# Gate/up weight sums of the feed-forward: operands taken from SBUF instead of DRAM, and the Scalar, Vector and GpSimd orders around them rearranged

A Trainium2 kernel in raw Bass, reviewed for correctness before it was run.

## The reference

~~~python
import jax, jax.numpy as jnp
from jax import lax
import numpy as np
D_MODEL = 1024
BATCH = 1
SEQ = 512
DEPTH = 1
DEC_BATCH = 1
DEC_SEQ = 32
PAST_LEN = 256
CHUNK = 64
EPS = 1e-6
NEG = -1e30
N_HEADS_A = 16
N_KV_A = 4
GROUP_A = N_HEADS_A // N_KV_A
HEAD_DIM_A = D_MODEL // N_HEADS_A
WINDOW = 128
WIN_CHUNKS = WINDOW // CHUNK
BAND = (WIN_CHUNKS + 1) * CHUNK
N_HEADS_B = 4
DV_B = D_MODEL // N_HEADS_B
DK_B = DV_B // 2
GATE_RANK = 16
GATE_TAU = 16.0
GLA_BLOCK = 16
D_FF = (((8 * D_MODEL + 2) // 3 + 255) // 256) * 256
WA_Q = N_HEADS_A * HEAD_DIM_A
WA_KV = N_KV_A * HEAD_DIM_A
WB_K = N_HEADS_B * DK_B
WB_V = N_HEADS_B * DV_B
SPLIT_SIZES = (WA_Q, WA_KV, WA_KV, WB_K, WB_K, WB_V, WB_V, GATE_RANK, D_MODEL, D_MODEL)
SPLIT_POINTS = tuple(int(v) for v in np.cumsum(SPLIT_SIZES)[:-1])
P_IN = int(sum(SPLIT_SIZES))
kernel_name = "hybrid_swa_sink_gla_stream_step"
def _rmsnorm(x, g):
    xf = x.astype(jnp.float32)
    y = xf * lax.rsqrt(jnp.mean(xf * xf, axis=-1, keepdims=True) + EPS)
    return (y * g.astype(jnp.float32)).astype(x.dtype)
def _alibi_slopes():
    return 2.0 ** (-8.0 * jnp.arange(1, N_HEADS_A + 1, dtype=jnp.float32) / N_HEADS_A)
def _alibi_band_bias(qpos, kpos):
    qc = qpos // CHUNK
    kc = kpos // CHUNK
    ok = ((kpos[:, None, :] >= 0) & (kc[:, None, :] <= qc[:, :, None])
          & (kc[:, None, :] >= qc[:, :, None] - WIN_CHUNKS))
    dist = jnp.abs(qpos[:, :, None] - kpos[:, None, :]).astype(jnp.float32)
    slopes = _alibi_slopes().reshape(N_KV_A, GROUP_A)
    bias = -slopes[None, :, :, None, None] * dist[:, None, None]
    return jnp.where(ok[:, None, None], bias, NEG)
def _band(x):
    B, T = x.shape[:2]
    nC = T // CHUNK
    xp = jnp.pad(x, ((0, 0), (WINDOW, 0), (0, 0), (0, 0)))
    xc = xp.reshape(B, nC + WIN_CHUNKS, CHUNK, *x.shape[2:])
    return jnp.concatenate([xc[:, j:j + nC] for j in range(WIN_CHUNKS + 1)], axis=2)
def _sink_attend(q, k, v, bias, sinks):
    s = jnp.einsum('bnqhgd,bnkhd->bnhgqk', q, k).astype(jnp.float32) * (HEAD_DIM_A ** -0.5) + bias
    sink = sinks.astype(jnp.float32).reshape(N_KV_A, GROUP_A)[None, None, :, :, None, None]
    m = jnp.maximum(jnp.max(s, axis=-1, keepdims=True), sink)
    p = jnp.exp(s - m)
    p = p / (jnp.sum(p, axis=-1, keepdims=True) + jnp.exp(sink - m))
    return jnp.einsum('bnhgqk,bnkhd->bnqhgd', p.astype(v.dtype), v)
def _gla(q, k, v, log_a, s0):
    B, T = q.shape[:2]
    nb = -(-T // GLA_BLOCK)
    pad = nb * GLA_BLOCK - T
    padf = lambda a: jnp.pad(a, ((0, 0), (0, pad), (0, 0), (0, 0)))
    blk = lambda a: padf(a).reshape(B, nb, GLA_BLOCK, *a.shape[2:]).astype(jnp.float32)
    qb, kb, vb, gb = blk(q), blk(k), blk(v), blk(log_a)
    cum = jnp.cumsum(gb, axis=2)
    last = cum[:, :, -1:]
    q_in = qb * jnp.exp(cum)
    k_in = kb * jnp.exp(-cum)
    k_out = kb * jnp.exp(last - cum)
    causal = jnp.tril(jnp.ones((GLA_BLOCK, GLA_BLOCK), jnp.float32))
    att = jnp.einsum('bnthd,bnshd->bnhts', q_in, k_in) * causal
    o_intra = jnp.einsum('bnhts,bnshv->bnthv', att, vb)
    dec = jnp.exp(last[:, :, 0])
    def step(S, xs):
        q_i, k_o, v_i, d_i = xs
        o = jnp.einsum('bthd,bhdv->bthv', q_i, S)
        S = S * d_i[..., None] + jnp.einsum('bshd,bshv->bhdv', k_o, v_i)
        return S, o
    xs = (jnp.moveaxis(q_in, 1, 0), jnp.moveaxis(k_out, 1, 0), jnp.moveaxis(vb, 1, 0), jnp.moveaxis(dec, 1, 0))
    S_T, o_inter = lax.scan(step, s0.astype(jnp.float32), xs)
    o = o_intra + jnp.moveaxis(o_inter, 0, 1)
    o = o.reshape(B, nb * GLA_BLOCK, *o.shape[3:])[:, :T]
    return o.astype(v.dtype), S_T
def _mix_projections(h, w_in, w_a2, b_a, g_q, g_k):
    B, T, _ = h.shape
    qa, ka, va, qb, kb, vb, rb, a1, ga, gb = jnp.split(h @ w_in, SPLIT_POINTS, axis=-1)
    qa = _rmsnorm(qa.reshape(B, T, N_HEADS_A, HEAD_DIM_A), g_q)
    ka = _rmsnorm(ka.reshape(B, T, N_KV_A, HEAD_DIM_A), g_k)
    va = va.reshape(B, T, N_KV_A, HEAD_DIM_A)
    qb = qb.reshape(B, T, N_HEADS_B, DK_B) * (DK_B ** -0.5)
    kb = kb.reshape(B, T, N_HEADS_B, DK_B)
    vb = vb.reshape(B, T, N_HEADS_B, DV_B)
    z = (a1 @ w_a2 + b_a).astype(jnp.float32)
    log_a = (jax.nn.log_sigmoid(z) / GATE_TAU).reshape(B, T, N_HEADS_B, DK_B)
    return qa, ka, va, qb, kb, vb, log_a, rb, ga, gb
def _merge(x, oa, ob, rb, ga, gb, g_ob, w_out):
    B, T, _ = x.shape
    ob = _rmsnorm(ob, g_ob).reshape(B, T, D_MODEL) * jax.nn.silu(rb)
    m = jax.nn.sigmoid(ga) * oa + jax.nn.sigmoid(gb) * ob
    return x + m @ w_out
def _ffn(x, g, w_gate, w_up, w_down):
    h = _rmsnorm(x, g)
    return x + (jax.nn.silu(h @ w_gate) * (h @ w_up)) @ w_down
def setup_inputs(seed: int = 0) -> dict:
    key = jax.random.key(seed)
    ks = jax.random.split(key, 20)
    nrm = lambda k, shape, s: jax.random.normal(k, shape, jnp.float32) * s
    L = min(WINDOW, PAST_LEN)
    return {
        "x_prompt": nrm(ks[0], (BATCH, SEQ, D_MODEL), 1.0),
        "x_sample": nrm(ks[1], (DEC_BATCH, DEC_SEQ, D_MODEL), 1.0),
        "cache_swa_k": nrm(ks[2], (DEPTH, DEC_BATCH, L, N_KV_A, HEAD_DIM_A), 1.0),
        "cache_swa_v": nrm(ks[3], (DEPTH, DEC_BATCH, L, N_KV_A, HEAD_DIM_A), 1.0),
        "state_gla": nrm(ks[4], (DEPTH, DEC_BATCH, N_HEADS_B, DK_B, DV_B), 0.5),
        "w_in": nrm(ks[5], (DEPTH, D_MODEL, P_IN), D_MODEL ** -0.5),
        "w_a2": nrm(ks[6], (DEPTH, GATE_RANK, WB_K), GATE_RANK ** -0.5),
        "b_a": nrm(ks[7], (DEPTH, WB_K), 0.1),
        "g_q": 1.0 + nrm(ks[8], (DEPTH, HEAD_DIM_A), 0.02),
        "g_k": 1.0 + nrm(ks[9], (DEPTH, HEAD_DIM_A), 0.02),
        "sinks": nrm(ks[10], (DEPTH, N_HEADS_A), 0.5),
        "g_ob": 1.0 + nrm(ks[11], (DEPTH, DV_B), 0.02),
        "w_out": nrm(ks[12], (DEPTH, D_MODEL, D_MODEL), D_MODEL ** -0.5),
        "g_mix": 1.0 + nrm(ks[13], (DEPTH, D_MODEL), 0.02),
        "g_ffn": 1.0 + nrm(ks[14], (DEPTH, D_MODEL), 0.02),
        "w_gate": nrm(ks[15], (DEPTH, D_MODEL, D_FF), D_MODEL ** -0.5),
        "w_up": nrm(ks[16], (DEPTH, D_MODEL, D_FF), D_MODEL ** -0.5),
        "w_down": nrm(ks[17], (DEPTH, D_FF, D_MODEL), D_FF ** -0.5),
    }
def reference(x_prompt, x_sample, cache_swa_k, cache_swa_v, state_gla, w_in, w_a2, b_a,
              g_q, g_k, sinks, g_ob, w_out, g_mix, g_ffn, w_gate, w_up, w_down):
    B, T, _ = x_prompt.shape
    nC = T // CHUNK
    qpos_p = jnp.arange(T, dtype=jnp.int32).reshape(nC, CHUNK)
    kpos_p = (jnp.arange(nC, dtype=jnp.int32)[:, None] * CHUNK - WINDOW
              + jnp.arange(BAND, dtype=jnp.int32)[None, :])
    bias_p = _alibi_band_bias(qpos_p, kpos_p)
    x = x_prompt
    pk, pv, ps = [], [], []
    for l in range(DEPTH):
        h = _rmsnorm(x, g_mix[l])
        qa, ka, va, qb, kb, vb, log_a, rb, ga, gb = _mix_projections(h, w_in[l], w_a2[l], b_a[l], g_q[l], g_k[l])
        oa = _sink_attend(qa.reshape(B, nC, CHUNK, N_KV_A, GROUP_A, HEAD_DIM_A),
                          _band(ka), _band(va), bias_p, sinks[l]).reshape(B, T, D_MODEL)
        ob, s_new = _gla(qb, kb, vb, log_a, jnp.zeros((B, N_HEADS_B, DK_B, DV_B), jnp.float32))
        x = _merge(x, oa, ob, rb, ga, gb, g_ob[l], w_out[l])
        x = _ffn(x, g_ffn[l], w_gate[l], w_up[l], w_down[l])
        pk.append(ka[:, T - WINDOW:])
        pv.append(va[:, T - WINDOW:])
        ps.append(s_new)
    y_prompt = x
    Bd, Tq, _ = x_sample.shape
    L = cache_swa_k.shape[2]
    qpos_s = (PAST_LEN + jnp.arange(Tq, dtype=jnp.int32))[None]
    kpos_s = (PAST_LEN - L + jnp.arange(L + Tq, dtype=jnp.int32))[None]
    bias_s = _alibi_band_bias(qpos_s, kpos_s)
    x = x_sample
    sk, sv, ss = [], [], []
    for l in range(DEPTH):
        h = _rmsnorm(x, g_mix[l])
        qa, ka, va, qb, kb, vb, log_a, rb, ga, gb = _mix_projections(h, w_in[l], w_a2[l], b_a[l], g_q[l], g_k[l])
        k_all = jnp.concatenate([cache_swa_k[l].astype(ka.dtype), ka], axis=1)[:, None]
        v_all = jnp.concatenate([cache_swa_v[l].astype(va.dtype), va], axis=1)[:, None]
        oa = _sink_attend(qa.reshape(Bd, 1, Tq, N_KV_A, GROUP_A, HEAD_DIM_A),
                          k_all, v_all, bias_s, sinks[l]).reshape(Bd, Tq, D_MODEL)
        ob, s_new = _gla(qb, kb, vb, log_a, state_gla[l])
        x = _merge(x, oa, ob, rb, ga, gb, g_ob[l], w_out[l])
        x = _ffn(x, g_ffn[l], w_gate[l], w_up[l], w_down[l])
        sk.append(ka)
        sv.append(va)
        ss.append(s_new)
    y_sample = x
    return (y_prompt, y_sample, jnp.stack(pk), jnp.stack(pv), jnp.stack(ps),
            jnp.stack(sk), jnp.stack(sv), jnp.stack(ss))
_drawn_inputs = setup_inputs
def setup_inputs(seed=0):
    import zlib
    import numpy as np
    out = dict(_drawn_inputs(seed))
    spreads = {}
    factors = {'g_q': 40.533, 'sinks': 200.0, 'g_ob': 8.0, 'g_ffn': 4.048}
    for name, (base, spread) in spreads.items():
        noise = np.random.default_rng([zlib.crc32(name.encode()), seed]).standard_normal(out[name].shape)
        drawn = base * np.exp(spread * noise) if base else spread * noise
        out[name] = __import__('jax').numpy.asarray(drawn.astype(out[name].dtype))
    for name, factor in factors.items():
        out[name] = (out[name] * factor).astype(out[name].dtype)
    return out
~~~

## The kernel before

This version passed the check below.

Parts that the change does not touch are left out, as marked.

~~~python
from contextlib import ExitStack
import numpy as np
import concourse.bass as bass
from concourse import mybir
F32 = mybir.dt.float32
F32R = mybir.dt.float32r
ALU = mybir.AluOpType
ACT = mybir.ActivationFunctionType
P = 128
D = 1024
SEQ = 512
DEC = 32
T = SEQ + DEC
TH = T // 2
KC = D // P
EPS = 1e-6
NEG = -1e30
HEADS_A, KV_A, HD = 16, 4, 64
CHUNK, WINDOW = 64, 128
HEADS_B, DK, DV = 4, 128, 256
RANK = 16
TAU = 16.0
O_QA, O_KA, O_VA = 0, 1024, 1280
O_QB, O_KB, O_VB, O_RB = 1536, 2048, 2560, 3584
O_A1, O_GA, O_GB = 4608, 4624, 5648
RING = 4
LN_EXP, EXP_TANH = "natural_log_exp_and_others", "exp_and_others"
TOK = [(j * P, P) for j in range(SEQ // P)] + [(SEQ, DEC)]
NJ = len(TOK)
SJ = NJ - 1
ROWS_ACT, ROWS_DVE = (0, 2, 4), (1, 3)
SCALE_ACT, SCALE_DVE = (0, 2), (1, 3, 4)
# ... lines 33 to 44 left out
IN_TILES = input_tiles()
N_IN = len(IN_TILES)
TILE_OF = {(kind, i): n for n, (kind, i, _) in enumerate(IN_TILES)}
OUT0 = N_IN
FF_GROUPS = [8, 8, 6]
# ... lines 50 to 55 left out
N_TILES = _n
N_SMALL = 7
USES = [2 if kind in ("vB", "vA", "kA", "qA") else 1 for kind, _, _ in IN_TILES]
USES += [1] * (N_TILES - N_IN)
PAIRS = [(g, GU0[g] + 2 * i) for g, m in enumerate(FF_GROUPS) for i in range(m)]
FIRST = [sum(FF_GROUPS[:g]) for g in range(len(FF_GROUPS))]
PAIR_OF = {}
# ... lines 63 to 65 left out
HK = KC // 2
POST_TILES = [n for n in range(N_IN) if USES[n] == 2]
# ... lines 68 to 71 left out
GH = HEADS_A // KV_A
UNITS = [(g, j) for g in range(KV_A) for j in range(NJ)]
NU = len(UNITS)
NB = 2
LAG = 2
UNIT0 = TILE_OF["ga", 1]
EARLY = 2
SOON = 5
KEYS_OUT = TILE_OF["qA", 2]
# ... lines 81 to 84 left out
GLA_INPUTS = [4 * h + (4 if h else 3) for h in range(HEADS_B)]
GLA_FINISH = [n + (2 if h == HEADS_B - 1 else 1) for h, n in enumerate(GLA_INPUTS)]
# ... lines 87 to 93 left out
NORMS = norm_order()
# ... lines 95 to 99 left out
def mixer_program(nc, x_prompt, x_sample, cache_k, cache_v, state, w_in, w_a2, b_a, g_q, g_k, sinks,
                  g_ob, w_out, g_mix, g_ffn, w_gate, w_up, w_down,
                  y_prompt, y_sample, nk_p, nv_p, ns_p, nk_s, nv_s, ns_s):
    with ExitStack() as ctx:
        def sem(name):
            return ctx.enter_context(nc.semaphore(name))
        def tensor(where, name, shape, dt=F32):
            return where.enter_context(nc.sbuf_tensor(name, shape, dt))
# ... lines 108 to 124 left out
        G_MIX, G_FFN, B_A, G_OB, G_Q, G_K = 0, 8, 16, 20, 22, 23
# ... lines 126 to 145 left out
        CB = tensor(gla, "CB", [P, HEADS_B, NJ, P + 1])
# ... lines 147 to 149 left out
        S = tensor(gla, "S", [P, 3, DV])
# ... lines 151 to 217 left out
        G = [ctx.enter_context(nc.psum_tensor(f"G{s}", [P, 2 * 512], F32)) for s in range(2)]
        X = [ctx.enter_context(nc.psum_tensor(f"X{s}", [P, 2 * 512], F32)) for s in range(2)]
        XB = [X[b // 2][:, 512 * (b % 2):512 * (b % 2) + 512] for b in range(4)]
        TURNED = [X[0], X[1], G[1]]
        BANKS = [[G[1][:, 0:TH], G[1][:, 512:512 + TH], G[0][:, 0:TH], G[0][:, 512:512 + TH]],
# ... lines 223 to 285 left out
        gb_used = sem("gb_used")
        m_ok = sem("m_ok")
        m_hi_ok = sem("m_hi_ok")
        m_lo_ok = sem("m_lo_ok")
        xt_done = sem("xt_done")
        xt_ok = sem("xt_ok")
        x2_sq = sem("x2_sq")
        x2_sum = sem("x2_sum")
        x2_ssq = sem("x2_ssq")
        f_in = sem("f_in")
        f_hi_ok = sem("f_hi_ok")
        f_ok = sem("f_ok")
        in_xcol = [sem("in_xcol0"), sem("in_xcol1")]
        fin_ok = sem("fin_ok")
        x_added = sem("x_added")
        in_s1 = [sem("in_s1_0"), sem("in_s1_1")]
        s1_ok = [sem("s1_ok0"), sem("s1_ok1")]
        s2_ok = [sem("s2_ok0"), sem("s2_ok1")]
        s3_ok = [sem("s3_ok0"), sem("s3_ok1")]
        s4_ok = sem("s4_ok")
        neg_ok = sem("neg_ok")
        neg4_ok = sem("neg4_ok")
        pair_hi = sem("pair_hi")
        pair_lo = sem("pair_lo")
        c4_hi_ok = sem("c4_hi_ok")
        c4_lo_ok = sem("c4_lo_ok")
        prod_done = sem("prod_done")
        p1_ok = sem("p1_ok")
        evicted = sem("evicted")
        gate_ok = sem("gate_ok")
        silu_ok = sem("silu_ok")
# ... lines 317 to 321 left out
        y_out = [sem("y_out0"), sem("y_out1")]
        def raw_free(eng, n):
            before = n - RING
            if before in PAIR_OF:
                q = PAIR_OF[before]
                eng.wait_ge(pair_lo, 3 * q + (1 if PAIRS[q][1] == before else 2))
                if PAIRS[q][1] == before:
                    eng.wait_ge(neg4_ok, q + 1)
            else:
# ... lines 331 to 333 left out
        def _(sp):
            def load_rows(js):
                for j in js:
                    t0, nt = TOK[j]
                    src = x_sample[0] if j == SJ else x_prompt[0, t0:t0 + nt, :]
                    sp.dma_start(xtok[0:nt, j, :], src).then_inc(in_x[j], 16)
            def twice(g):
                return g.unsqueeze(1).broadcast_to([1, 2, HD])
            load_rows(range(NJ))
            for dst, src in [
                    (prow[G_MIX:G_MIX + 8, :], g_mix[0].rearrange("(r n) -> r n", n=P)),
                    (prow[G_FFN:G_FFN + 8, :], g_ffn[0].rearrange("(r n) -> r n", n=P)),
# ... lines 346 to 349 left out
                    (srow[:, :], sinks)]:
                sp.dma_start(dst, src).then_inc(in_small, 16)
            for n, (_kind, _i, runs) in enumerate(IN_TILES):
                if n == 1:
                    sp.wait_ge(in_small, 16 * N_SMALL)
                    sp.wait_ge(in_x[SJ], 16)
                if n >= RING:
                    raw_free(sp, n)
                at = 0
                for col, width in runs:
                    src = w_in[0, :, col:col + width].rearrange("(k p) n -> p k n", p=P)
                    sp.dma_start(wraw[:, n % RING, :, at:at + width], src).then_inc(
                        wload[n % RING], 32 // len(runs))
                    at += width
                if n == RING - 1:
                    for dst, src in [(wa2[:, :], w_a2[0]),
                                     (kc_tok[:, :], cache_k[0, 0].rearrange("t h d -> t (h d)")),
                                     (vc[:, :], cache_v[0, 0].rearrange("t h d -> t (h d)")),
                                     (Sin[:, :, :], state[0, 0].rearrange("h k v -> k h v"))]:
                        sp.dma_start(dst, src).then_inc(in_caches, 16)
            def weights(n, w, row0, kc, col):
                raw_free(sp, n)
                src = w[0, row0:row0 + kc * P, col:col + P].rearrange("(k p) n -> p k n", p=P)
                sp.dma_start(wraw[:, n % RING, 0:kc, :], src).then_inc(wload[n % RING], 32)
            def up_weights(q, n, col):
                raw_free(sp, n)
                src = w_up[0, :, col:col + P].rearrange("(k p) n -> p k n", p=P)
                sp.dma_start(wraw[:, n % RING, HK:KC, :], src[:, HK:KC, :]).then_inc(wload[n % RING], 32)
                if q >= 2:
                    sp.wait_ge(pair_lo, 3 * (q - 1))
                sp.dma_start(csum[q % 2][:, 0], src[:, 0:HK, :]).then_inc(in_s1[q % 2], 16)
            def residual(i):
                if i >= 2:
                    sp.wait_ge(xt_done, i - 1)
                c = slice(i * P, (i + 1) * P)
                sp.dma_start(xcol[:, i % 2, 0:SJ, :], x_prompt[0, :, c].rearrange("(j p) n -> p j n", p=P))\
                    .then_inc(in_xcol[i % 2], 16)
                sp.dma_start(xcol[0:DEC, i % 2, SJ, :], x_sample[0, :, c]).then_inc(in_xcol[i % 2], 16)
            for i in range(RING):
                weights(OUT0 + i, w_out, 0, KC, i * P)
            sp.wait_ge(gb_used, KC)
            sp.wait_ge(qk_done, NU)
            residual(0)
            residual(1)
            for i in range(RING, KC):
                weights(OUT0 + i, w_out, 0, KC, i * P)
                residual(i - 2)
            for g, m in enumerate(FF_GROUPS):
                for i in range(m):
                    c = (FIRST[g] + i) * P
                    weights(GU0[g] + 2 * i, w_gate, 0, KC, c)
                    up_weights(FIRST[g] + i, GU0[g] + 2 * i + 1, c)
                    if g == 0 and i < 2:
                        residual(KC - 2 + i)
                for i in range(KC):
                    weights(DN0[g] + i, w_down, FIRST[g] * P, m, i * P)
        @block.gpsimd
        def _(pool):
            pool.memset(ident[:, :], 0.0).then_inc(pool_step, 1)
            pool.memset(cmask[:, :], 1.0).then_inc(pool_step, 1)
            pool.wait_ge(pool_step, 2)
            pool.affine_select(out=ident[:, :], in_=ident[:, :], compare_op=ALU.not_equal, fill=1.0,
                               base=0, pattern=[[-1, P]], channel_multiplier=1).then_inc(const_pool, 1)
            pool.iota(dist[:, :], pattern=[[-1, 2 * P]], base=P, channel_multiplier=1,
                      allow_small_or_imprecise_dtypes=True).then_inc(const_pool, 1)
            pool.affine_select(out=cmask[:, :], in_=cmask[:, :], compare_op=ALU.is_ge, fill=0.0,
                               base=0, pattern=[[1, P]], channel_multiplier=-1).then_inc(pool_step, 1)
            pool.wait_ge(pool_step, 3)
            cm = cmask[:, :].rearrange("p (b n) -> p b n", b=4)
            pool.affine_select(out=cm, in_=cm, compare_op=ALU.is_ge, fill=0.0, base=0,
                               pattern=[[-32, 4], [0, 32]], channel_multiplier=1).then_inc(const_pool, 1)
            def low_part(slot):
                pool.tensor_tensor(w_lo[:, slot, :, :], wraw[:, slot, :, :],
                                   w_hi[:, slot, :, :].bitcast(F32), ALU.subtract).then_inc(w_split, 1)
            def add_up(dst, q, half, done):
                g, _ = PAIRS[q]
                src = w_up[0, half * HK * P:(half + 1) * HK * P, q * P:(q + 1) * P]
                pool.dma_start(dst, src.rearrange("(k p) n -> p k n", p=P), accum_op=ALU.add).then_inc(done, 16)
            def first_sums(q):
                _, n = PAIRS[q]
                pool.wait_ge(in_s1[q % 2], 16 * (q // 2 + 1))
                add_up(csum[q % 2][:, 0], q, 1, s1_ok[q % 2])
                pool.wait_ge(neg_ok, 2 * q + 1)
                add_up(wraw[:, (n + 1) % RING, 0:HK, :], q, 0, s3_ok[q % 2])
                pool.wait_ge(neg_ok, 2 * q + 2)
                pool.wait_ge(s1_ok[q % 2], 16 * (q // 2 + 1))
                pool.dma_start(csum[q % 2][:, 1], csum[q % 2][:, 0], accum_op=ALU.add).then_inc(s2_ok[q % 2], 16)
            def last_sum(q):
                pool.wait_ge(neg4_ok, q + 1)
                pool.wait_ge(s2_ok[q % 2], 16 * (q // 2 + 1))
                pool.dma_start(csum4[:, :, :], csum[q % 2][:, 1], accum_op=ALU.add).then_inc(s4_ok, 16)
            def lows(ns):
                for n in ns:
                    pool.wait_ge(hi_done, gemms(n + 1))
                    low_part(n % RING)
            lows(range(GU0[0]))
            for g, m in enumerate(FF_GROUPS):
                q0 = FIRST[g]
                first_sums(q0)
                last_sum(q0)
                first_sums(q0 + 1)
                for q in range(q0, q0 + m):
                    if q + 1 < q0 + m:
                        last_sum(q + 1)
                    if q + 2 < q0 + m:
                        first_sums(q + 2)
                lows(range(DN0[g], DN0[g] + KC))
        @block.tensor
        def _(pe):
            def chunk(slot, ps, kc, last, b_hi, b_lo):
                for b in range(2):
                    cols = slice(b * TH, (b + 1) * TH)
                    o = ps[:, 512 * b:512 * b + TH]
                    pe.matmul(o, w_hi[:, slot, kc, :], b_hi[:, kc, cols], start=(kc == 0), stop=False)
                    pe.matmul(o, w_hi[:, slot, kc, :], b_lo[:, kc, cols], start=False, stop=False)
                    mm = pe.matmul(o, w_lo[:, slot, kc, :], b_hi[:, kc, cols], start=False, stop=(kc == last))
                return mm
            pe.wait_ge(const_pool, 1)
            pe.wait_ge(const_dve, 1)
            pe.wait_ge(in_small, 16 * N_SMALL)
            pe.transpose(G[0][:, 0:24], prow[:, :], ident[0:24, 0:24])
# ... lines 471 to 701 left out
            def gate_up(q):
# ... lines 703 to 713 left out
                elif q == FIRST[g]:
                    for r in range(2):
                        pe.wait_ge(set_free[(n + r) % 2], uses_before(n + r))
                pe.wait_ge(pair_lo, 3 * q + 1)
                product(b1, w_hi[:, r0, k1], w_lo[:, r0, k1], fa_hi[:, :, 0], fa_lo[:, :, 0],
                        ready=now(0))
                pe.wait_ge(pair_lo, 3 * q + 3)
                product(b5, c_hi[s][:, 0], c_lo[s][:, 0], fa_hi[:, :, 1], fa_lo[:, :, 1])
                if q == 0:
# ... lines 723 to 742 left out
            for g, m in enumerate(FF_GROUPS):
                for q in range(FIRST[g], FIRST[g] + m):
                    gate_up(q)
                for i in range(KC):
                    n = DN0[g] + i
                    pe.wait_ge(w_split, gemms(n + 1))
                    pe.wait_ge(set_free[n % 2], uses_before(n))
                    if i < 2:
                        pe.wait_ge(evicted, 6 * (FIRST[g] + m - 1))
                    for kc in range(m):
                        if i == 0:
                            pe.wait_ge(mid_ok, FIRST[g] + kc + 1)
                        mm = chunk(n % RING, G[n % 2], kc, m - 1, h_hi, h_lo)
                    mm.then_inc(gemm_done, 1)
                    if g == len(FF_GROUPS) - 1:
                        if i == 0:
                            pe.wait_ge(evicted, 6 * len(PAIRS))
                        if i >= 1:
                            turn_rows(i - 1)
            turn_rows(KC - 1)
        @block.scalar
        def _(act):
            steps = [0]
            def link(ins):
                steps[0] += 1
                ins.then_inc(act_step, 1)
                act.wait_ge(act_step, steps[0])
            def high_part(n):
                act.wait_ge(wload[n % RING], 32 * (n // RING + 1))
                before = n - RING
                if before in PAIR_OF:
                    act.wait_ge(prod_done, 7 * (PAIR_OF[before] + 1))
                elif before >= 0:
                    act.wait_ge(gemm_done, gemms(before + 1))
                act.activation(w_hi[:, n % RING, :, :], wraw[:, n % RING, :, :], ACT.Copy)\
                    .then_inc(pair_hi if n in PAIR_OF else hi_done, 1)
            def negatives(q):
                _, n = PAIRS[q]
                act.wait_ge(wload[n % RING], 32 * (n // RING + 1))
                raw_free(act, n + 1)
                act.activation(wraw[:, (n + 1) % RING, 0:HK, :], wraw[:, n % RING, 0:HK, :], ACT.Copy, scale=-1.0)\
                    .then_inc(neg_ok, 1)
                if q >= 2:
                    act.wait_ge(pair_lo, 3 * (q - 1))
                act.activation(csum[q % 2][:, 1], wraw[:, n % RING, 0:HK, :], ACT.Copy, scale=-1.0)\
                    .then_inc(neg_ok, 1)
            def last_negative(q):
                _, n = PAIRS[q]
                if q >= 1:
                    act.wait_ge(c4_lo_ok, q)
                act.activation(csum4[:, :, :], wraw[:, n % RING, HK:KC, :], ACT.Copy, scale=-1.0)\
                    .then_inc(neg4_ok, 1)
            def up_high_part(q):
                act.wait_ge(s3_ok[q % 2], 16 * (q // 2 + 1))
                high_part(PAIRS[q][1] + 1)
            def sums_high_part(q):
                act.wait_ge(s2_ok[q % 2], 16 * (q // 2 + 1))
                if q >= 2:
                    act.wait_ge(prod_done, 7 * (q - 1))
                act.activation(c_hi[q % 2][:, :], csum[q % 2][:, :], ACT.Copy).then_inc(pair_hi, 1)
            def last_sum_high_part(q):
                act.wait_ge(s4_ok, 16 * (q + 1))
                if q >= 1:
                    act.wait_ge(prod_done, 7 * q)
                act.activation(c4_hi[:, :, :], csum4[:, :, :], ACT.Copy).then_inc(c4_hi_ok, 1)
            act.preload_act_table_set(LN_EXP)
            act.wait_ge(const_dve, 3)
# ... lines 810 to 817 left out
            act.wait_ge(x_sums, len(ROWS_DVE))
            link(act.activation(rs[:, 0:NJ], rv[:, 0:NJ], ACT.Ln, scale=1.0 / D, bias=eps[:, :]))
            act.activation(rt[:, 0:NJ], rs[:, 0:NJ], ACT.Exp, scale=-0.5).then_inc(r_ok, 1)
            high_part(0)
            act.wait_ge(x_root, 1)
# ... lines 823 to 828 left out
            for c in range(KC):
# ... lines 830 to 832 left out
                act.activation(h_hi[:, c, :], TURNED[c % 3][:, 0:T], ACT.Copy,
                               scale=param[:, G_MIX + c:G_MIX + c + 1]).then_inc(h_hi_ok, 1)
            high_part(3)
            def gate_logs(h):
# ... lines 837 to 846 left out
            def gla_exps(h, part):
                if part == 0:
                    if h >= 2:
                        act.wait_ge(gla_state, h - 1)
                    act.wait_ge(cum_ok, HEADS_B)
                    act.activation(dec[:, h % 2, :], CB[:, h, :, P], ACT.Exp, scale=1.0 / TAU).then_inc(e_ok, 1)
                    act.wait_ge(d_ok, 5 * h + 1)
                    act.activation(tB[:, 0:T], tA[:, 0:T], ACT.Exp, scale=1.0 / TAU).then_inc(e_ok, 1)
                    act.activation(tC[:, 0:T], tA[:, 0:T], ACT.Exp, scale=-1.0 / TAU).then_inc(e_ok, 1)
                elif part == 1:
                    act.wait_ge(d_ok, 5 * h + 2)
                    act.activation(tB[:, 0:SEQ], tA[:, 0:SEQ], ACT.Exp, scale=1.0 / TAU).then_inc(e_ok, 1)
                    act.wait_ge(d_ok, 5 * h + 3)
                    act.activation(tC[:, 0:SEQ], tA[:, 0:SEQ], ACT.Exp, scale=1.0 / TAU).then_inc(e_ok, 1)
                else:
                    act.wait_ge(d_ok, 5 * h + 4)
                    act.activation(tB[:, 0:T], tA[:, 0:T], ACT.Exp, scale=1.0 / TAU).then_inc(e_ok, 1)
                    act.wait_ge(d_ok, 5 * h + 5)
                    act.activation(tC[:, :].rearrange("p (c n) -> p c n", n=P), CB[:, h, :, 1:P + 1],
                                   ACT.Exp, scale=1.0 / TAU).then_inc(e_ok, 1)
            def gla_copy_keys(h):
                act.wait_ge(gla_att, h + 1)
                link(act.activation(kot[:, 0:4, :], XB[3].rearrange("p (c n) -> p c n", c=4), ACT.Copy))
                act.activation(kot[0:DEC, SJ, :], XB[2][0:DEC, P:2 * P], ACT.Copy).then_inc(gla_kot, 1)
            def gla_copy_out(h):
                act.wait_ge(gla_out, h + 1)
# ... lines 873 to 879 left out
            def root():
                link(act.activation(rs[:, :], rv[:, :], ACT.Ln))
                act.activation(rt[:, :], rs[:, :], ACT.Exp, scale=-0.5).then_inc(r_ok, 1)
            def free_raw(n):
                last = [m for m in POST_TILES if m < n and m % 2 == n % 2]
# ... lines 885 to 888 left out
            def read_out(n):
# ... lines 890 to 893 left out
                if kind == "a1":
                    act.activation(h2(a1T[:, :]), ps[0:RANK], ACT.Copy).then_inc(set_free[s], 1)
                elif kind in ("kB", "qB"):
                    if i >= 2:
                        act.wait_ge(gla_out, i - 1)
                    dst = (kT if kind == "kB" else qT)[:, i % 2, :]
                    act.activation(h2(dst), ps, ACT.Copy,
                                   scale=1.0 if kind == "kB" else float(DK) ** -0.5).then_inc(set_free[s], 1)
                elif kind in ("vB", "vA"):
                    free_raw(n)
                    act.activation(h2(raw[:, s, :]), ps, ACT.Copy).then_inc(set_free[s], 1)
                elif kind in ("kA", "qA"):
                    free_raw(n)
                    act.wait_ge(gla_ssq, sum(gla_tile(h, 2) < n for h in range(HEADS_B)))
                    link(act.activation(h2(sq[:, s, :]), ps, ACT.Square))
                    g = G_K if kind == "kA" else G_Q
                    act.activation(h2(raw[:, s, :]), ps, ACT.Copy, scale=param[:, g:g + 1]).then_inc(set_free[s], 1)
                elif kind == "ga":
                    if i == 0:
                        act.wait_ge(gla_norm, HEADS_B)
                        for r in range(2):
                            act.wait_ge(s_out[r], 32 * HEADS_B // 2)
                    act.activation(h2(gaT[:, i, :]), ps, ACT.Tanh, scale=0.5).then_inc(set_free[s], 1)
                elif kind == "rb":
                    if i >= 1:
                        act.wait_ge(set_free[s], uses_before(n))
                    act.activation(h2(th[:, 0, :]), ps, ACT.Tanh, scale=0.5).then_inc(tanh_ok, 1)
                elif kind == "gb":
                    if i >= 1:
                        act.wait_ge(gb_used, i)
                    act.activation(h2(th[:, 1, :]), ps, ACT.Tanh, scale=0.5).then_inc(set_free[s], 1)
            def keys_out():
                act.wait_ge(kt_done, 1)
                link(act.activation(kout[:, 0, :], XB[0][:, 0:2 * P], ACT.Copy))
                link(act.activation(kcT[:, :, :], XB[2][:, 0:2 * P].rearrange("p (u n) -> p u n", u=2), ACT.Copy))
                act.activation(kout[0:DEC, 1, :], XB[1][0:DEC, 0:2 * P], ACT.Copy).then_inc(kt_out, 1)
                act.wait_ge(kt_out, 1)
                act.dma_start(nk_p[0, 0].rearrange("t h d -> t (h d)"), kout[:, 0, :]).then_inc(out_sem, 16)
                act.dma_start(nk_s[0, 0].rearrange("t h d -> t (h d)"), kout[0:DEC, 1, :]).then_inc(out_sem, 16)
                for dst, src in ((kST, kAT), (kcS, kcT)):
                    act.dma_start(dst[0:HD, :, :], src[HD:P, :, :]).then_inc(k_swapped, 16)
                    act.dma_start(dst[HD:P, :, :], src[0:HD, :, :]).then_inc(k_swapped, 16)
                for i in range(2):
                    n = TILE_OF["vA", i]
# ... lines 938 to 952 left out
            def unit_copy(u, a):
# ... lines 954 to 958 left out
                if j < SJ and lo == 0:
                    act.activation(probT[:, a, :, :, :], src, ACT.Copy).then_inc(pt_copied, 1)
                    return
                for kt in range(lo // P, 2):
# ... lines 963 to 971 left out
            def merged_high_part(i):
                act.wait_ge(m_ok, i + 1)
                dst = e_hi if i < EARLY else h_hi
                act.activation(dst[:, i, :], obT[:, i, :], ACT.Copy).then_inc(m_hi_ok, 1)
            for n in range(N_IN):
                for h in range(HEADS_B):
# ... lines 978 to 1023 left out
            for i in range(KC):
                n = OUT0 + i
                act.wait_ge(xt_done, i + 1)
                if i >= 2:
                    act.wait_ge(set_free[n % 2], uses_before(n))
                act.activation(xTi[:, i % 2, :], X[0][:, 0:T], ACT.Copy).then_inc(xt_ok, 1)
                act.wait_ge(fin_ok, i + 1)
                dst, src = (fa_hi[:, i], fin[:, 0:2]) if i < HK else (fb_hi[:, i - HK], fin[:, :])
                act.activation(dst, src, ACT.Copy).then_inc(f_hi_ok, 1)
                if i >= 2:
                    act.wait_ge(x2_sum, i - 1)
                act.activation(sq[:, i % 2, :], x2T[:, i, :], ACT.Square).then_inc(x2_sq, 1)
                if n + RING < GU0[0]:
                    high_part(n + RING)
                if i == KC - 4:
                    negatives(0)
                    last_negative(0)
                if i == KC - 2:
                    high_part(GU0[0])
                    up_high_part(0)
                    sums_high_part(0)
                    negatives(1)
            act.preload_act_table_set(LN_EXP)
# ... lines 1047 to 1049 left out
            def gate_tanh(q):
                act.wait_ge(gate_ok, q + 1)
                if q >= 1:
                    act.wait_ge(mid_ok, q)
                act.activation(tn, sg, ACT.Tanh, scale=0.5).then_inc(silu_ok, 1)
            def copy_p1(q):
                act.wait_ge(prod_done, 7 * q + 1)
                if q >= 1:
                    act.wait_ge(evicted, 6 * (q - 1) + 1)
                act.activation(p1[:, :], BANKS[q % 2][0], ACT.Copy).then_inc(p1_ok, 1)
            def mid_high_part(q):
                g, _ = PAIRS[q]
                act.wait_ge(fa_ok, q + 1)
                if q == FIRST[g] and g >= 1:
                    act.wait_ge(gemm_done, gemms(DN0[g - 1] + KC))
                act.activation(h_hi[:, q - FIRST[g], :], tn, ACT.Copy).then_inc(mid_hi_ok, 1)
            for g, m in enumerate(FF_GROUPS):
                for q in range(FIRST[g], FIRST[g] + m):
                    last_sum_high_part(q)
                    if q > FIRST[g]:
                        gate_tanh(q - 1)
                    copy_p1(q)
                    if q + 1 < FIRST[g] + m:
                        high_part(PAIRS[q + 1][1])
                        up_high_part(q + 1)
                    else:
                        high_part(DN0[g])
                        high_part(DN0[g] + 1)
                    if q > FIRST[g]:
                        mid_high_part(q - 1)
                    if q + 1 < FIRST[g] + m:
                        last_negative(q + 1)
                        sums_high_part(q + 1)
                    if q + 2 < FIRST[g] + m:
                        negatives(q + 2)
                gate_tanh(FIRST[g] + m - 1)
                mid_high_part(FIRST[g] + m - 1)
                if g == len(FF_GROUPS) - 1:
                    break
                for i in range(2, KC):
                    high_part(DN0[g] + i)
                q = FIRST[g + 1]
                negatives(q)
                last_negative(q)
                high_part(PAIRS[q][1])
                up_high_part(q)
                sums_high_part(q)
                negatives(q + 1)
            def rows_out(i):
                act.wait_ge(yt_done, i + 1)
                if i >= 2:
                    act.wait_ge(y_out[i % 2], 32 * (i // 2))
                link(act.activation(ytok[:, i % 2, 0:4, :], X[i % 2][:, 0:SEQ].rearrange("p (j n) -> p j n", n=P),
                                    ACT.Copy))
                act.activation(ytok[0:DEC, i % 2, SJ, :], X[i % 2][0:DEC, SEQ:SEQ + P], ACT.Copy).then_inc(y_ok, 1)
                act.wait_ge(y_ok, i + 1)
                c = slice(i * P, (i + 1) * P)
# ... lines 1107 to 1109 left out
            for i in range(2, KC):
                high_part(DN0[-1] + i)
                if i >= RING:
                    rows_out(i - RING)
# ... lines 1114 to 1119 left out
        def _(dve):
            steps = [0]
            def link(ins):
                steps[0] += 1
                ins.then_inc(dve_step, 1)
                dve.wait_ge(dve_step, steps[0])
            def refine(x, r, t, done=None):
                link(dve.scalar_tensor_tensor(out=t, in0=x, scalar=-0.5, in1=r, op0=ALU.mult, op1=ALU.mult))
                link(dve.tensor_tensor(t, t, r, ALU.mult))
# ... lines 1129 to 1131 left out
                else:
                    ins.then_inc(done, 1)
            dve.memset(ones[:, :], 1.0).then_inc(const_dve, 1)
            dve.memset(rv[:, 0:NJ], 1.0).then_inc(const_dve, 1)
# ... lines 1136 to 1254 left out
            def gla_states(h):
# ... lines 1256 to 1264 left out
                dve.scalar_tensor_tensor(out=Ssmp[:, h % 2, :], in0=Sin[:, h, :], scalar=dec[:, h % 2, SJ:SJ + 1],
                                         in1=XB[3][:, 0:DV], op0=ALU.mult, op1=ALU.add).then_inc(gla_state, 1)
            def mean_square(ps, scale, read):
                dve.tensor_scalar(h2(rv[:, :]), halves(ps), scale, EPS, ALU.mult, ALU.add).then_inc(*read)
            def gla_add(h):
                dve.wait_ge(gla_sq, h + 1)
# ... lines 1271 to 1283 left out
            def second_use(n):
# ... lines 1285 to 1287 left out
                if kind in ("vB", "vA"):
                    dst = vB[:, (i // 2) % 2] if kind == "vB" else vA
                    f = slice((i % 2) * P, (i % 2) * P + P)
                    link(dve.tensor_copy(dst[:, 0:4, f], ps[:, 0:SEQ].rearrange("p (j n) -> p j n", n=P)))
                    dve.tensor_copy(dst[0:DEC, SJ, f], ps[0:DEC, SEQ:SEQ + P]).then_inc(set_free[s], 1)
                else:
                    mean_square(ps, 1.0 / HD, (set_free[s], 1))
# ... lines 1295 to 1299 left out
                    dst = kAT if kind == "kA" else qAT
                    dve.tensor_tensor(dst[:, i, :], raw[:, s, :], rt[:, :], ALU.mult).then_inc(norm_done, 1)
            def biases(pair):
                if pair == 0:
# ... lines 1304 to 1448 left out
            def low_parts(q, k):
# ... lines 1450 to 1454 left out
                else:
                    lo, raw_w, hi = c_lo[q % 2][:, :], csum[q % 2][:, :], c_hi[q % 2][:, :]
                dve.tensor_tensor(lo, raw_w, hi.bitcast(F32), ALU.subtract).then_inc(pair_lo, 1)
            def last_sum_low_part(q):
                dve.wait_ge(c4_hi_ok, q + 1)
                dve.tensor_tensor(c4_lo[:, :, :], csum4[:, :, :], c4_hi[:, :, :].bitcast(F32), ALU.subtract)\
# ... lines 1461 to 1466 left out
            def evict_7(q):
# ... lines 1468 to 1472 left out
                dve.tensor_tensor(up[:, TH:T], b5, up[:, TH:T], ALU.add).then_inc(evicted, 1)
            def evict_2(q):
                dve.wait_ge(prod_done, 7 * q + 5)
                dve.tensor_tensor(sg[:, 0:TH], BANKS[q % 2][0], rt[:, 0:TH], ALU.mult).then_inc(evicted, 1)
            def evict_4(q):
                dve.wait_ge(prod_done, 7 * q + 6)
                dve.tensor_tensor(up[:, 0:TH], BANKS[q % 2][3], u2[:, :], ALU.add).then_inc(evicted, 1)
# ... lines 1480 to 1488 left out
            def mid_low_part(q):
                i = q - FIRST[PAIRS[q][0]]
                dve.wait_ge(mid_hi_ok, q + 1)
                dve.tensor_tensor(h_lo[:, i, :], tn, h_hi[:, i, :].bitcast(F32), ALU.subtract).then_inc(mid_ok, 1)
# ... lines 1493 to 1502 left out
                f_low_part(i)
                add_squares(i)
                if i == KC - 2:
                    for part in range(3):
                        low_parts(0, part)
            k = len(NORMS)
            dve.wait_ge(x2_ssq, 1)
            mean_square(X[1], 1.0 / D, (norm_done, 1))
            dve.wait_ge(norm_done, k + 1)
            dve.wait_ge(r_ok, k + 2)
            refine(rv[:, :], rt[:, :], rs[:, :])
            link(dve.tensor_scalar(rv[:, :], rt[:, :], 0.5, None, ALU.mult))
            for g, m in enumerate(FF_GROUPS):
                for q in range(FIRST[g], FIRST[g] + m):
                    more = q + 1 < FIRST[g] + m
                    last_sum_low_part(q)
                    if q > FIRST[g]:
                        gated(q - 1)
                    if more:
                        low_parts(q + 1, 0)
                    evict_6(q)
                    if q > FIRST[g]:
                        mid_low_part(q - 1)
                    evict_7(q)
                    if more:
                        low_parts(q + 1, 1)
                    evict_2(q)
                    if more:
                        low_parts(q + 1, 2)
                    evict_4(q)
                    evict_3(q)
                gated(FIRST[g] + m - 1)
                mid_low_part(FIRST[g] + m - 1)
                for i in range(KC):
                    n = DN0[g] + i
                    dve.wait_ge(gemm_done, gemms(n + 1))
                    x = x2T[:, i, :]
                    if g or i:
                        dve.wait_ge(x_added, g * KC + i)
                    dve.tensor_tensor(h2(rs[:, :]), halves(G[n % 2]), h2(rv[:, :]), ALU.mult)\
                        .then_inc(set_free[n % 2], 1)
                    dve.wait_ge(set_free[n % 2], uses_before(n) + 1)
                    dve.tensor_tensor(x, x, rs[:, :], ALU.add).then_inc(x_added, 1)
                    if i == KC - 2 and g < len(FF_GROUPS) - 1:
                        for part in range(3):
                            low_parts(FIRST[g + 1], part)
_INS = ["x_prompt", "x_sample", "cache_swa_k", "cache_swa_v", "state_gla", "w_in", "w_a2", "b_a", "g_q", "g_k",
        "sinks", "g_ob", "w_out", "g_mix", "g_ffn", "w_gate", "w_up", "w_down"]
_OUTS = [(1, SEQ, D), (1, DEC, D), (1, 1, WINDOW, KV_A, HD), (1, 1, WINDOW, KV_A, HD),
         (1, 1, HEADS_B, DK, DV), (1, 1, DEC, KV_A, HD), (1, 1, DEC, KV_A, HD), (1, 1, HEADS_B, DK, DV)]
def kernel(**inputs):
# ... lines 1554 to 1557 left out
    for name in _INS:
        a = np.ascontiguousarray(inputs[name])
        arrays[f"in_{name}_dram"] = a
        args.append(nc.dram_tensor(f"in_{name}_dram", a.shape, mybir.dt.from_np(a.dtype),
                                   kind="ExternalInput").ap())
    for i, shape in enumerate(_OUTS):
        args.append(nc.dram_tensor(f"out_{i}_dram", shape, F32, kind="ExternalOutput").ap())
# ... lines 1565 to 1568 left out
~~~

## The change

The gate and up projections use a seven-product scheme that needs S1 = A21+A22, A21−A11, S2 = S1−A11 and S2−A12, built with accumulating DMAs. The change loads each `w_up` tile once into `wraw`. ScalarE then seeds `csum` with A21 and −A11, and the sums are formed SBUF to SBUF, so the extra reads of `w_up` from HBM disappear. The pair loops on ScalarE, VectorE and GpSimd are reordered so that the last sum is needed later and the next pair's seeds are produced earlier.

~~~diff
--- before.py
+++ after.py
@@ -297,9 +297,8 @@
         f_ok = sem("f_ok")
         in_xcol = [sem("in_xcol0"), sem("in_xcol1")]
         fin_ok = sem("fin_ok")
         x_added = sem("x_added")
-        in_s1 = [sem("in_s1_0"), sem("in_s1_1")]
         s1_ok = [sem("s1_ok0"), sem("s1_ok1")]
         s2_ok = [sem("s2_ok0"), sem("s2_ok1")]
         s3_ok = [sem("s3_ok0"), sem("s3_ok1")]
         s4_ok = sem("s4_ok")
@@ -370,15 +369,8 @@
             def weights(n, w, row0, kc, col):
                 raw_free(sp, n)
                 src = w[0, row0:row0 + kc * P, col:col + P].rearrange("(k p) n -> p k n", p=P)
                 sp.dma_start(wraw[:, n % RING, 0:kc, :], src).then_inc(wload[n % RING], 32)
-            def up_weights(q, n, col):
-                raw_free(sp, n)
-                src = w_up[0, :, col:col + P].rearrange("(k p) n -> p k n", p=P)
-                sp.dma_start(wraw[:, n % RING, HK:KC, :], src[:, HK:KC, :]).then_inc(wload[n % RING], 32)
-                if q >= 2:
-                    sp.wait_ge(pair_lo, 3 * (q - 1))
-                sp.dma_start(csum[q % 2][:, 0], src[:, 0:HK, :]).then_inc(in_s1[q % 2], 16)
             def residual(i):
                 if i >= 2:
                     sp.wait_ge(xt_done, i - 1)
                 c = slice(i * P, (i + 1) * P)
@@ -397,9 +389,9 @@
             for g, m in enumerate(FF_GROUPS):
                 for i in range(m):
                     c = (FIRST[g] + i) * P
                     weights(GU0[g] + 2 * i, w_gate, 0, KC, c)
-                    up_weights(FIRST[g] + i, GU0[g] + 2 * i + 1, c)
+                    weights(GU0[g] + 2 * i + 1, w_up, 0, KC, c)
                     if g == 0 and i < 2:
                         residual(KC - 2 + i)
                 for i in range(KC):
                     weights(DN0[g] + i, w_down, FIRST[g] * P, m, i * P)
@@ -420,20 +412,16 @@
                                pattern=[[-32, 4], [0, 32]], channel_multiplier=1).then_inc(const_pool, 1)
             def low_part(slot):
                 pool.tensor_tensor(w_lo[:, slot, :, :], wraw[:, slot, :, :],
                                    w_hi[:, slot, :, :].bitcast(F32), ALU.subtract).then_inc(w_split, 1)
-            def add_up(dst, q, half, done):
-                g, _ = PAIRS[q]
-                src = w_up[0, half * HK * P:(half + 1) * HK * P, q * P:(q + 1) * P]
-                pool.dma_start(dst, src.rearrange("(k p) n -> p k n", p=P), accum_op=ALU.add).then_inc(done, 16)
             def first_sums(q):
-                _, n = PAIRS[q]
-                pool.wait_ge(in_s1[q % 2], 16 * (q // 2 + 1))
-                add_up(csum[q % 2][:, 0], q, 1, s1_ok[q % 2])
-                pool.wait_ge(neg_ok, 2 * q + 1)
-                add_up(wraw[:, (n + 1) % RING, 0:HK, :], q, 0, s3_ok[q % 2])
+                r1 = (PAIRS[q][1] + 1) % RING
                 pool.wait_ge(neg_ok, 2 * q + 2)
+                pool.dma_start(csum[q % 2][:, 0], wraw[:, r1, HK:KC, :], accum_op=ALU.add).then_inc(s1_ok[q % 2], 16)
+                pool.dma_start(wraw[:, r1, 0:HK, :], csum[q % 2][:, 1], accum_op=ALU.add).then_inc(s3_ok[q % 2], 16)
+            def second_sum(q):
                 pool.wait_ge(s1_ok[q % 2], 16 * (q // 2 + 1))
+                pool.wait_ge(s3_ok[q % 2], 16 * (q // 2 + 1))
                 pool.dma_start(csum[q % 2][:, 1], csum[q % 2][:, 0], accum_op=ALU.add).then_inc(s2_ok[q % 2], 16)
             def last_sum(q):
                 pool.wait_ge(neg4_ok, q + 1)
                 pool.wait_ge(s2_ok[q % 2], 16 * (q // 2 + 1))
@@ -445,15 +433,19 @@
             lows(range(GU0[0]))
             for g, m in enumerate(FF_GROUPS):
                 q0 = FIRST[g]
                 first_sums(q0)
+                second_sum(q0)
+                first_sums(q0 + 1)
                 last_sum(q0)
-                first_sums(q0 + 1)
+                second_sum(q0 + 1)
                 for q in range(q0, q0 + m):
+                    if q + 2 < q0 + m:
+                        first_sums(q + 2)
                     if q + 1 < q0 + m:
                         last_sum(q + 1)
                     if q + 2 < q0 + m:
-                        first_sums(q + 2)
+                        second_sum(q + 2)
                 lows(range(DN0[g], DN0[g] + KC))
         @block.tensor
         def _(pe):
             def chunk(slot, ps, kc, last, b_hi, b_lo):
@@ -777,14 +769,13 @@
                 act.activation(w_hi[:, n % RING, :, :], wraw[:, n % RING, :, :], ACT.Copy)\
                     .then_inc(pair_hi if n in PAIR_OF else hi_done, 1)
             def negatives(q):
                 _, n = PAIRS[q]
-                act.wait_ge(wload[n % RING], 32 * (n // RING + 1))
-                raw_free(act, n + 1)
-                act.activation(wraw[:, (n + 1) % RING, 0:HK, :], wraw[:, n % RING, 0:HK, :], ACT.Copy, scale=-1.0)\
-                    .then_inc(neg_ok, 1)
+                for r in (n, n + 1):
+                    act.wait_ge(wload[r % RING], 32 * (r // RING + 1))
                 if q >= 2:
                     act.wait_ge(pair_lo, 3 * (q - 1))
+                act.activation(csum[q % 2][:, 0], wraw[:, (n + 1) % RING, 0:HK, :], ACT.Copy).then_inc(neg_ok, 1)
                 act.activation(csum[q % 2][:, 1], wraw[:, n % RING, 0:HK, :], ACT.Copy, scale=-1.0)\
                     .then_inc(neg_ok, 1)
             def last_negative(q):
                 _, n = PAIRS[q]
@@ -1064,25 +1055,24 @@
                     act.wait_ge(gemm_done, gemms(DN0[g - 1] + KC))
                 act.activation(h_hi[:, q - FIRST[g], :], tn, ACT.Copy).then_inc(mid_hi_ok, 1)
             for g, m in enumerate(FF_GROUPS):
                 for q in range(FIRST[g], FIRST[g] + m):
-                    last_sum_high_part(q)
+                    more = q + 1 < FIRST[g] + m
                     if q > FIRST[g]:
                         gate_tanh(q - 1)
                     copy_p1(q)
-                    if q + 1 < FIRST[g] + m:
-                        high_part(PAIRS[q + 1][1])
-                        up_high_part(q + 1)
-                    else:
-                        high_part(DN0[g])
-                        high_part(DN0[g] + 1)
+                    high_part(PAIRS[q + 1][1] if more else DN0[g])
                     if q > FIRST[g]:
                         mid_high_part(q - 1)
-                    if q + 1 < FIRST[g] + m:
-                        last_negative(q + 1)
-                        sums_high_part(q + 1)
                     if q + 2 < FIRST[g] + m:
                         negatives(q + 2)
+                    last_sum_high_part(q)
+                    if more:
+                        up_high_part(q + 1)
+                        sums_high_part(q + 1)
+                        last_negative(q + 1)
+                    else:
+                        high_part(DN0[g] + 1)
                 gate_tanh(FIRST[g] + m - 1)
                 mid_high_part(FIRST[g] + m - 1)
                 if g == len(FF_GROUPS) - 1:
                     break
@@ -1514,23 +1504,23 @@
             link(dve.tensor_scalar(rv[:, :], rt[:, :], 0.5, None, ALU.mult))
             for g, m in enumerate(FF_GROUPS):
                 for q in range(FIRST[g], FIRST[g] + m):
                     more = q + 1 < FIRST[g] + m
-                    last_sum_low_part(q)
                     if q > FIRST[g]:
                         gated(q - 1)
                     if more:
                         low_parts(q + 1, 0)
                     evict_6(q)
                     if q > FIRST[g]:
                         mid_low_part(q - 1)
                     evict_7(q)
+                    last_sum_low_part(q)
+                    evict_2(q)
                     if more:
                         low_parts(q + 1, 1)
-                    evict_2(q)
+                    evict_4(q)
                     if more:
                         low_parts(q + 1, 2)
-                    evict_4(q)
                     evict_3(q)
                 gated(FIRST[g] + m - 1)
                 mid_low_part(FIRST[g] + m - 1)
                 for i in range(KC):
~~~

## The check

The check is the build for the chip, then a run in the instruction-level simulator with its race detector on. The run must end, and the outputs must be finite and agree with the reference within bounds. The ways it can end:

A. it passes
B. a data race: two accesses to the same memory (SBUF, PSUM or DRAM) that nothing orders, a PSUM bank conflict among them
C. a semaphore race: a wait that different increments can meet, or an increment or clear that is not ordered with a wait and can change what the wait sees
D. deadlock or hang: instructions wait on each other for ever, whether the build finds the cycle, the simulator stops, or the run times out
E. NaN or inf turns up in an output or on the way
F. wrong values: finite, but they differ from the reference by more than the check allows
G. a read of memory that was never written or still holds another tile's data, or an access out of bounds
H. the build refuses the kernel: no space, an operand or instruction that the hardware rules do not allow, or a check of the builder such as low-precision accumulation
I. the chip stops the program with an error

## The review, before the run

**Algebra.** `csum[:,0]` = A21, then += A22 gives S1. `wraw[r1,0:HK]` = A21, then += `csum[:,1]` = −A11. `csum[:,1]` then += S1 gives S2, and `csum4` = −A12 + S2. These are the same four operands as before, in fp32 with matching shapes. Values look right.

**Counts.**
- `weights` still adds 32 to `wload` per tile.
- `neg_ok` still gets two increments per pair, and `first_sums` waits for `2 * q + 2`.
- The order of `pair_hi` and `pair_lo` increments is unchanged.
- `in_s1` has no user left in the lines shown.

**Deadlock.**
- In ScalarE trip q, `negatives(q + 2)` needs `pair_lo` 3(q+1), which VectorE gives in trip q−1.
- `last_sum_high_part(q)` needs GpSimd's `last_sum(q)`. That needs `neg_ok` of pair q+1 and `neg4_ok` q+1, both from ScalarE trip q−1 or before the loop.
- `last_negative(q + 1)` needs `c4_lo_ok` q+1, given after `evict_7(q)`. From the visible eviction waits 5 and 6, that should need only the first four products.
- The prologues and group changes also close.

**First use of `csum`.** ScalarE now writes the half that SP used to load. It waits for `wload` of tile n+1, which SP issues after its own waits, so the old ordering is inherited.

**`csum[:,1]` between pairs.**
- `second_sum` rewrites it after `s3_ok`, so the read by the `wraw` accumulate is closed.
- Its next DMA reader is `last_sum(q)`: `pool.dma_start(csum4[:, :, :], csum[q % 2][:, 1], ...)`, whose completion is `s4_ok`. Only `last_sum_high_part(q)` waits for `s4_ok`.
- The next writer is `negatives(q + 2)`, which uses the same parity.
- Before the change, trip q began with `last_sum_high_part(q)` and ended with `negatives(q + 2)`, so the `s4_ok` wait protected the overwrite. Now `negatives(q + 2)` comes first.

Looking for another edge in trip 0, where `negatives(2)` overwrites `csum[0][:,1]`:
- `pair_lo` >= 3 says only that VectorE's `low_parts(0, 2)` is done.
- `wload` of tiles GU0+4 and GU0+5 carries SP's `raw_free`: `pair_lo` 1 and 2, and `neg4_ok` 1. `neg4_ok` 1 is raised before `last_sum(0)` may even be issued.
- `copy_p1(0)` waits for `prod_done` 1, the A11 product, which does not use the last sum.
- In later trips, `gate_tanh(q - 1)` and `mid_high_part(q - 1)` cover only pair q−1.
- Any later GpSimd DMA that ScalarE waits for, such as `s2_ok` of pair q+1, is waited for after the overwrite.

So the DMA read and the ScalarE write of the same bytes are unordered. In time the DMA probably finishes several microseconds earlier, so values may be right. A detector that follows semaphores should still report it.

**`wraw[r1, HK:KC]`.**
- The S1 accumulate now reads this slot, and its completion is `s1_ok`.
- SP reloads the slot after `pair_lo` 3q+2. The chain behind that is `up_high_part(q)`, which waits only for `s3_ok`.
- In steady state `last_negative(q)` follows `sums_high_part(q)`, so SP's `neg4_ok` wait brings in `s2_ok` and hence `s1_ok`.
- For the first pair of each group, `last_negative` still precedes `sums_high_part`, so nothing visible orders the read with the reload. The S1 DMA is issued ahead of the S3 DMA, but the Trainium skill's page on DMA says one queue does not order completions.

**Other buffers.**
- `csum[:,0]` is safe: VectorE's read is covered by `pair_lo`, and the S2 DMA by ScalarE's earlier `s2_ok` wait.
- `csum4`, `c4_hi` and `c4_lo` are safe through `c4_lo_ok` and `prod_done`.
- PSUM banks: the evictions keep their relative order.

**Least trust:** `negatives(q + 2)` placed ahead of `last_sum_high_part(q)`. The minimal repair is a wait on `s4_ok` for pair q before the write to `csum[q % 2][:, 1]`.

A 0.14, B 0.77, C 0.02, D 0.03, E 0.005, F 0.02, G 0.005, H 0.005, I 0.005

Forecast: B.

## The result

The version failed with a data race.

~~~text
RaceCondition: Single-core race (core 0)
WRITE(csum0) without proper synchronization with prior op READ(csum0) that updates s4_ok to 16, but this WRITE only waited on s4_ok >= 0. The prior op is SDMA packets on SWDGE queue 0 (qPoolDynamic) engines 0,1,2,3,4,5,6,7,8,9,10,11,12,13,14,15 (#5 on engine 0).
Prior Instruction I-515 :  PL DMACopy wait:S[s2_ok0]>=16 out=[dt.float32@csum4_set:[[512, 128], [1, 512]]] in=[dt.float32@csum0_set+512:[[1024, 128], [1, 512]]] queue=qPoolDynamic mode=Copy oob_is_err=True cce_op=AluOpType.add single_packet=False ant_dge_precooked=False  update:S[s4_ok]+=16
Current Instruction I-8981 : ACT Activation out=[dt.float32@csum0_set+512:[[1024, 128], [1, 512]]] in=[dt.float32@wraw_set+1024:[[4096, 128], [1, 512]], 0, -1, 0] func=ActivationFunctionType.Copy  update:S[neg_ok]++1
~~~

## The repair

A later version passed the same check. Against the failing version:

~~~diff
--- before.py
+++ after.py
@@ -768,18 +768,19 @@
                     act.wait_ge(gemm_done, gemms(before + 1))
                 act.activation(w_hi[:, n % RING, :, :], wraw[:, n % RING, :, :], ACT.Copy)\
                     .then_inc(pair_hi if n in PAIR_OF else hi_done, 1)
             def negatives(q):
                 _, n = PAIRS[q]
                 for r in (n, n + 1):
                     act.wait_ge(wload[r % RING], 32 * (r // RING + 1))
                 if q >= 2:
                     act.wait_ge(pair_lo, 3 * (q - 1))
+                    act.wait_ge(s4_ok, 16 * (q - 1))
                 act.activation(csum[q % 2][:, 0], wraw[:, (n + 1) % RING, 0:HK, :], ACT.Copy).then_inc(neg_ok, 1)
                 act.activation(csum[q % 2][:, 1], wraw[:, n % RING, 0:HK, :], ACT.Copy, scale=-1.0)\
                     .then_inc(neg_ok, 1)
             def last_negative(q):
                 _, n = PAIRS[q]
                 if q >= 1:
                     act.wait_ge(c4_lo_ok, q)
                 act.activation(csum4[:, :, :], wraw[:, n % RING, HK:KC, :], ACT.Copy, scale=-1.0)\
                     .then_inc(neg4_ok, 1)
~~~

## Why

The fault is in the ScalarE pair loop. `negatives(q + 2)` now stands before `last_sum_high_part(q)`, and nothing else there waits for the DMA that may still be reading `csum[q % 2][:, 1]`.

**Identifying the two accesses.**
- The prior instruction adds `csum0_set+512` into `csum4_set`, waits for `S[s2_ok0]>=16` and "updates s4_ok to 16". `last_sum` alone raises `s4_ok`, by 16 per call, so 16 is the first call, `last_sum(0)`.
- The offset 512 is HK·P = 4·128, which is `csum[0][:, 1]`.
- "#5 on engine 0" agrees if it is counted from zero. GpSimd issues S1(0), S3(0), S2(0), S1(1), S3(1), then the DMA of `last_sum(0)`.
- The current instruction is the second activation of `negatives`. It writes `csum[q % 2][:, 1]`, reads slot 1 of `wraw` and raises `neg_ok`.
- It had waited only for "s4_ok >= 0". `negatives(0)` comes before the read. `negatives(4)` comes after `last_sum_high_part(0)`, which waits for 16. So the writer is `negatives(2)`, in trip q = 0.

**Order of events in trip 0.** ScalarE runs `copy_p1(0)`, `high_part` of the next gate tile, `negatives(2)`, then `last_sum_high_part(0)`. Besides the waits of `high_part` (the load of the next gate tile and an earlier GEMM), before the write it waits for:
- `prod_done` 1, a product that does not use the last sum;
- `wload` of the two tiles of pair 2, behind which SP waits for `pair_lo` and `neg4_ok` 1. `neg4_ok` 1 is a condition for issuing the DMA, not a sign that it ended;
- `pair_lo` 3.

None of these implies that `s4_ok` has reached 16. In the earlier version trip q began with `last_sum_high_part(q)`, whose `act.wait_ge(s4_ok, 16 * (q + 1))` protected `negatives(q + 2)` at the end of the trip. The reorder removed that protection without replacing it.

The same gap exists in every trip with `q + 2 < FIRST[g] + m`: 6 + 6 + 4 = 16 trips. Only the first was reported.

**The repair.** One line is added: `act.wait_ge(s4_ok, 16 * (q - 1))`, under `if q >= 2`.
- `negatives(q)` overwrites the buffer of pair q−2. `last_sum(q - 2)` is call number q−1, so its full completion is exactly 16(q−1).
- The shared count is not ambiguous. `last_sum(q + 1)` needs `neg4_ok` q+2, hence `c4_lo_ok` q+1, and so it is issued only after `s4_ok` 16(q+1).
- The wait creates no cycle. `last_sum(q)` needs only ScalarE work from trip q−1 or earlier.

It is a cure, not a way to silence the check: the write now comes after the reader's full completion. Part of the reorder's gain may be given back, because ScalarE meets in `negatives(q + 2)` the same `s4_ok` value that `last_sum_high_part(q)` needs next. The cost was not run.

**Not part of the fault.** The loads through `weights`, the removal of `in_s1` and `add_up`, the split into `first_sums` and `second_sum`, and the VectorE order all remain in the version that passed.

**Not settled.** Whether any value came out wrong in the failing version is not shown, because the run stopped at the race. Moving `last_sum_high_part(q)` back in front of `negatives(q + 2)` should also restore the order (not run).

## On a chip

It could do harm on a chip: if the ScalarE write overtook the DMA's read, `csum4` would receive −A11 of pair q+2 in place of part of S2, and the product with it would be finite but wrong. That rests on the code, and on the Trainium skill's page "DMA: Bandwidth & Descriptors", by which a count short of the full one does not show that a DMA has ended. How often the write would win the race is not shown by any run.

## The review in hindsight

The review named the right buffer, the right two instructions and the right trip. The deciding step was "Now `negatives(q + 2)` comes first", followed by going through other waits ScalarE passes in trip 0. Noting that `neg4_ok` 1 is "raised before `last_sum(0)` may even be issued" kept SP's wait from being counted as protection. Its proposed minimal repair is in substance the one that passed, which puts the wait one activation earlier, before both writes to `csum`.

There is one real flaw, in the second doubt about `wraw[r1, HK:KC]`. The review dismissed the order of the S1 and S3 DMAs with "one queue does not order completions". The hazard there is a read by S1 against a later reload, not a write.

The Trainium skill's page "DMA: Bandwidth & Descriptors" says that when a later descriptor on an engine's queue completes, the earlier one has finished reading, though not necessarily writing. It also says that on GpSimd's path all 16 engines post the increment. Both DMAs cover 128 partitions on the same queue, so full `s3_ok` covers S1's read. The repaired version left this place alone and passed. Separating the read hazard from the write hazard would have closed the doubt.

## What to carry to other kernels

When work is moved earlier on an engine, list the waits it used to stand behind, and for each buffer it overwrites find which of them covered the last reader. A wait inside a neighbouring helper can protect a buffer that helper never names, as the `s4_ok` wait in `last_sum_high_part` did for `csum`. A semaphore that allows a DMA to be issued says nothing about its end; before a compute instruction or a DMA on another queue overwrites its source, check that the overwrite is ordered after the DMA's full completion count, or after that of a later DMA on the same queue that posts its increment on all the earlier one's engines, with the trip arithmetic written out, and that no other DMA in flight can fill that count.
